# A change to a kernel

A Trainium2 kernel in raw Bass. Each change is traced through the code before it is run; then its result is given, and at the end why.

## The inputs

From the reference program:

~~~python
D_MODEL = 1024
BATCH = 1
SEQ = 256
DEPTH = 2
LRU_WIDTH = D_MODEL // 2
LRU_HEADS = 8
LRU_HEAD_DIM = LRU_WIDTH // LRU_HEADS
CONV_WIDTH = 4
LRU_C = 8.0
RWKV_WIDTH = D_MODEL // 2
RWKV_HEAD_DIM = 64
RWKV_HEADS = RWKV_WIDTH // RWKV_HEAD_DIM
DECAY_LORA = 64
AAA_LORA = 64
GATE_LORA = 128
RWKV_IN = 3 * RWKV_WIDTH + DECAY_LORA + AAA_LORA + GATE_LORA
EVEN_IN = 2 * LRU_WIDTH + RWKV_IN
GN_EPS = 64e-5
DIFF_HEAD_DIM = 64
DIFF_HEADS = D_MODEL // (2 * DIFF_HEAD_DIM)
DIFF_V_DIM = 2 * DIFF_HEAD_DIM
QKV_DIM = 2 * DIFF_HEADS * 2 * DIFF_HEAD_DIM + DIFF_HEADS * DIFF_V_DIM
ROPE_DIM = DIFF_HEAD_DIM // 4
ROPE_THETA = 500000.0
Q_BLOCK = 128
FFN_DIM = 2816
N_EXPERTS = 8
TOP_K = 2
EXPERT_DIM = 3584
RMS_EPS = 1e-6
F32 = jnp.float32
HEAD_DIM = 64
H_MLA = 8
H_MOBA = 8
MLA_WIDTH = H_MLA * HEAD_DIM
MOBA_WIDTH = H_MOBA * HEAD_DIM
D_MIX = MLA_WIDTH + MOBA_WIDTH
Q_LORA = 256
KV_LORA = 128
NOPE_DIM = 64
ROPE_DIM_2 = 32
V_DIM = HEAD_DIM
QK_DIM = NOPE_DIM + ROPE_DIM_2
def setup_inputs(seed=0):
    out = dict(first_inputs(seed))
    for name, value in second_inputs(seed + 1).items():
        if name != "x":
            out[name + "_2"] = value
    return out
def setup_inputs(seed=0):
    import zlib
    import numpy as np
    out = dict(_drawn_inputs(seed))
    spreads = {}
    factors = {'e_gate_a_b': 8.0,
     'e_gate_x_b': 8.0,
     'e_k_k': 5.003,
     'e_k_a': 2.867,
     'e_gn_w': 3.784,
     'e_gn_b': 3.861,
     'o_k_norm': 3.204,
     'o_lambda_q1': 2.719,
     'o_subln': 4.035,
     'norm_g_2': 8.0,
     'b_ada_2': 8.0,
     'mla_q_norm_g_2': 8.0,
     'mla_w_uq_2': 2.847,
     'mla_kv_norm_g_2': 8.0,
     'mla_q_g_2': 8.0,
     'mla_k_g_2': 8.0,
     'moba_q_g_2': 8.0,
     'moba_k_g_2': 8.0,
     'rel_bias_2': 4.944}
    for name, (base, spread) in spreads.items():
        noise = np.random.default_rng([zlib.crc32(name.encode()), seed]).standard_normal(out[name].shape)
        drawn = base * np.exp(spread * noise) if base else spread * noise
        out[name] = __import__('jax').numpy.asarray(drawn.astype(out[name].dtype))
    for name, factor in factors.items():
        out[name] = (out[name] * factor).astype(out[name].dtype)
    return out
~~~

## The kernel

This version passes the check below. Parts that the changes do not touch are left out, as marked.

~~~python
import math
from contextlib import ExitStack
import numpy as np
import concourse.bass as bass
from concourse import mybir
F32 = mybir.dt.float32
F32R = mybir.dt.float32r
I32 = mybir.dt.int32
U32 = mybir.dt.uint32
ALU = mybir.AluOpType
ACT = mybir.ActivationFunctionType
AX = mybir.AxisListType.X
P = 128
T = 256
TT = T // P
D = 1024
KD = D // P
BANK = 512
# ... lines 19 to 43 left out
W_O_UNITS = [(c, 0, m) for c in range(2) for m in range(2)]
# ... lines 45 to 101 left out
        self.bank = []
        self.index = {}
    def add(self, name, who, bank=None):
        self.index[name] = len(self.by)
        self.bank.append(len(self.by) % 8 if bank is None else bank)
        self.by.append(who)
# ... lines 108 to 113 left out
    def filled(self, name):
        return self.index[name] + 1
# ... lines 116 to 122 left out
def make_plan():
    plan = Plan()
    add = plan.add
# ... lines 126 to 181 left out
    last = len(FFN_CHUNKS) - 1
# ... lines 183 to 205 left out
    norm("mix1", 0)
    add(("Dn", last, 1, 1), "v")
    for u in (2, 3):
# ... lines 209 to 222 stand in the diff
    add(("mod", 2), "v", 4)
    for u in range(4):
        add(("qkT", u), "av"[u % 2], 2 + u)
    for c, j, m in QKV_UNITS:
        if j:
            chunk(c, m)
    for u in range(4, 8):
# ... lines 230 to 242 stand in the diff
        add(("oT", u), "v", 4 + u)
    for m in range(TT):
        add(("w_o", 0, m), "v", m)
    add(("w_o", 1, 0), "v", 2)
    for u in range(2):
        add(("moe", "xT", u), "av"[u], 4 + u)
    add(("w_o", 1, 1), "v", 3)
# ... lines 250 to 299 left out
PLAN = make_plan()
# ... lines 301 to 303 left out
        self.index = {}
# ... lines 305 to 308 left out
        self.before = []
# ... lines 310 to 320 left out
    def add(self, name, dims, src, fill, split=True):
        self.index[name] = len(self.rows)
        self.rows.append((name, dims, src, fill if not split else None))
        if split:
            self.place_next()
            self.split.append(name)
            if fill is None:
                self.firsts += 1
            self.used[name] = ("fill", fill) if fill is not None else ("half", self.firsts)
# ... lines 330 to 390 left out
NAMES = ["x", "positions", "e_ln_mix", "e_w_in", "e_conv_w", "e_conv_b", "e_gate_a_w", "e_gate_a_b",
         "e_gate_x_w", "e_gate_x_b", "e_lru_lambda", "e_shift_mu", "e_w0", "e_w2", "e_a0", "e_a2",
         "e_g2", "e_k_k", "e_k_a", "e_r_k", "e_gn_w", "e_gn_b", "e_w_out", "e_ln_ffn", "e_ffn_gate",
         "e_ffn_up", "e_ffn_down", "o_ln_mix", "o_w_qkv", "o_q_norm", "o_k_norm", "o_lambda_q1",
         "o_lambda_k1", "o_lambda_q2", "o_lambda_k2", "o_subln", "o_w_o", "o_ln_ffn", "o_router",
         "o_moe_gate", "o_moe_up", "o_moe_down", "c_2", "positions_2", "norm_g_2", "w_ada_2",
# ... lines 397 to 403 stand in the diff
ZV = ZQ + 1024
ZGB = ZV + 512
class Chain:
    def __init__(self, eng, own):
        self.eng, self.own, self.made = eng, own, {}
    def __call__(self, instruction, to=None):
        sem = self.own if to is None else to
# ... lines 411 to 413 left out
    def once_more(self, sem):
        self.made[sem.num] += 1
        self.eng.sem_inc(sem, 1)
def build(nc, I, consts, buckets, out):
# ... lines 418 to 420 left out
    with ctx:
        def sb(name, shape, dt=F32):
            return ctx.enter_context(nc.sbuf_tensor(name, shape, dt))
        def sem(name):
            return ctx.enter_context(nc.semaphore(name))
        X = sb("X", [P, TT, D])
# ... lines 427 to 430 left out
        YT = sb("YT", [P, KD, T])
# ... lines 432 to 442 left out
        bank = ctx.enter_context(nc.psum_tensor("bank", [P, 8 * BANK], F32))
        banks = [bank[:, i * BANK:(i + 1) * BANK] for i in range(8)]
        def R(at, n):
            assert at + n <= 25930
            return BIG[:, 12288 + at:12288 + at + n]
        def cst(name):
            at, n = WHERE[name]
            return CST[:, at:at + n]
# ... lines 451 to 454 left out
        def small(n):
            small_at[0] += n
            assert small_at[0] <= 768
            return SM[:, small_at[0] - n:small_at[0]]
        IDENT = cst("ident")
        filled = sem("bank_filled")
# ... lines 461 to 464 left out
        low_ready = sem("weight_half_low_ready")
# ... lines 466 to 526 left out
        qk_sums = sem("qk_sums_ready")
        qk_squares = sem("qk_squares_ready")
        qk_roots = sem("qk_roots_ready")
# ... lines 530 to 536 stand in the diff
        moe_in = sem("moe_input_ready")
        gap_ready = sem("router_gap_ready")
        gap_exp = sem("router_exp_ready")
# ... lines 540 to 561 left out
        def fill(pe, name):
            i = PLAN.index[name]
            before = PLAN.emptied_before(i)
            if before is not None:
                pe.wait_ge(emptied[before[0]], before[1])
            return banks[PLAN.bank[i]]
        def take(eng, name):
            eng.wait_ge(filled, PLAN.filled(name))
            return banks[PLAN.bank[PLAN.index[name]]]
        def wait_taken(eng, name):
            i = PLAN.index[name]
            who = PLAN.by[i]
            eng.wait_ge(emptied[who], sum(w == who for w in PLAN.by[:i + 1]))
# ... lines 575 to 579 left out
        def wait_used(eng, name):
            how, what = halves.used[name]
            if how == "fill":
                eng.wait_ge(filled, PLAN.filled(what))
# ... lines 584 to 592 left out
        def v3(ap, n):
            return ap.rearrange("p (a b) -> p a b", a=n)
# ... lines 595 to 632 left out
        GSQ = v3(R(9728, 1024), TT)
# ... lines 634 to 652 left out
        YEH, YEL = (split_part(f"expert_result_{part}", 12288 + 22528 + 1024 * j, 1024)
                    .rearrange("p (n c) -> p n c", n=2) for j, part in enumerate(("high", "low")))
        E_PT = v3(split_part("expert_places_transposed", 12288 + 24832, 256), TT)
        WM = {at: split_part(f"weights_at_{at}", at, HALF_TILE) for at in sorted({a for pair in halves.pairs for a in pair})}
        HTH, HTL = ([split_part(f"hidden_{part}{i}", 12288 + 20480 + 2048 * i + 1024 * j, 1024)
                     .rearrange("p (m k s) -> p m k s", m=TT, k=4) for i in range(2)]
                    for j, part in enumerate(("high", "low")))
        XTH = v3(split_part("x_high", 0, 2048, xn_base), KD)
        XTL = v3(split_part("x_low", 0, 2048, xt_base), KD)
        GMOE = R(24576, D)
        JUNK = YT[:, 4:6, :].rearrange("p a b -> p (a b)")
# ... lines 664 to 676 stand in the diff
        QK = v3(R(14144, 3072), TT)
        KV = v3(R(17216, 2048), TT)
        SQ2 = v3(R(19264, 3072), TT)
# ... lines 680 to 699 left out
        s_rs = [small(2) for _ in range(6)]
        s_half = small(16)
        s_l = [small(4) for _ in range(6)]
        s_omka = small(4)
        s_omm = small(CT_RW)
        s_kn = small(16)
        s_pl = small(16).rearrange("p (c k) -> p c k", c=4)
        s_mean = small(16)
        s_var = small(16)
        s_qk = small(64)
        s_ang = small(96)
# ... lines 711 to 722 stand in the diff
        s_ixf = small(16).rearrange("p (m e) -> p m e", m=TT)
        s_w = small(2 * TT)
        s_oh = small(2 * TT * NE).rearrange("p (k m e) -> p k m e", k=2, m=TT)
        s_mask = small(TT * NE).rearrange("p (m e) -> p m e", m=TT)
        combs = small(TT * (ITEMS + 1)).rearrange("p (m e) -> p m e", m=TT)
        places = small(TT * (ITEMS + 1)).rearrange("p (m e) -> p m e", m=TT)
        s_comb, comb_before = combs[:, :, 1:ITEMS + 1], combs
        s_place, place_next = places[:, :, 0:ITEMS], places[:, :, 1:ITEMS + 1]
        s_cnt = small(NE)
        s_over = small(NE)
# ... lines 733 to 790 left out
        def e_take(eng, it, name):
            eng.wait_ge(m_filled, it * E_N + (E_N + E_PLAN.index[name] + 1))
# ... lines 793 to 796 left out
        def e_tile_used(eng, it, q):
            kind, c, j = E_TILES[q]
            if kind == "Dn":
                eng.wait_ge(down_done, it * N_DOWN + E_DOWN.index((kind, c, j)) + 1)
            elif j == last_of(c):
                eng.wait_ge(m_filled, it * E_N + E_PLAN.index[(kind, c, halves_of(c) - 1)] + 1)
            else:
                eng.wait_ge(m_first, it * N_INNER + E_INNER.index((kind, c, j)) + 1)
# ... lines 805 to 822 left out
        def expert_loads(sp):
            sp.wait_ge(low_ready, halves.split.index(("w_o", 1, 1)) + 1)
            for q in range(RAW):
                e_load(sp, 0, q)
            sp.wait_ge(filled, PLAN.filled(("w_o", 1, 1)))
# ... lines 828 to 842 left out
        def bc(a, axis, shape):
            return a.unsqueeze(axis).broadcast_to(shape)
        @block.sync
        def _(sp):
            sp.dma_start(X[:, :, :], I["x"][0].rearrange("(m p) d -> p m d", p=P)).then_inc(x_loaded, 16)
            sp.dma_start(CST[:, 0:P], consts[:, 0:P]).then_inc(ident_loaded, 16)
            for i, (name, dims, src, fill_after) in enumerate(halves.rows):
# ... lines 850 to 854 left out
                elif i >= RAW:
                    before = halves.rows[i - RAW]
                    if before[3] is not None:
                        sp.wait_ge(filled, PLAN.filled(before[3]))
                    else:
                        sp.wait_ge(low_ready, halves.split.index(before[0]) + 1)
# ... lines 861 to 869 left out
        def _(pool):
# ... lines 871 to 873 left out
            def inverse_root(n):
                pool.wait_ge(mean_square, n + 1)
                g.tensor_tensor(out=s_rs[n], in0=s_ms[n], in1=s_half[:, 0:2], op=ALU.pow).then_inc(inverse_rms, 1)
# ... lines 877 to 881 left out
            def o_root(hf):
                pool.wait_ge(o_sums, hf + 1)
# ... lines 884 to 904 left out
            wait_taken(pool, "bias")
# ... lines 906 to 922 left out
            pool.wait_ge(filled, PLAN.filled(("Up", 0, 1)))
# ... lines 924 to 936 left out
        def _(pe):
            mm = nc.tensor.matmul
# ... lines 939 to 1007 left out
            def w_in(c, j):
                units = w_in_units(c)
# ... lines 1010 to 1013 left out
                for u in units:
                    b = w_in_banks[u]
                    for i in range(2):
                        w = slice((2 * (u % 2) + i) * P, (2 * (u % 2) + i + 1) * P)
                        for k in range(4):
                            x = 4 * j + k
                            end = k == 3 and i == 1
# ... lines 1021 to 1147 left out
            mm(b[0:NE, 0:BIAS_ROW], s_relb[0:32, :], BUCK[0:32, :], start=True, stop=True).then_inc(filled, 1)
# ... lines 1149 to 1241 left out
            def unit(name, j, m, signal_half=True):
                if j == 0:
                    open_banks[name, m] = fill(pe, name + (m,))
                b = open_banks[name, m]
                high, low = split_half(pe, name + (j,))
                t = slice(m * P, (m + 1) * P)
                for k in range(4):
                    x = 4 * j + k
                    signal = (filled if j else first_half_used if m else None) if k == 3 else None
                    three_passes(b, XTH[:, x, t], high[:, k, :], XTL[:, x, t], low[:, k, :], x == 0, x == KD - 1, signal)
            def qkv_unit(n):
                c, j, m = QKV_UNITS[n]
                unit(("qkv", c), j, m)
            def heads_to_channels(hf):
                pe.wait_ge(diff_ready, hf + 1)
                for u in range(4 * hf, 4 * hf + 4):
                    b = fill(pe, ("qkT", u))
                    for j in range(2):
                        at = u % 4 // 2 * D + (4 * hf + u % 2 * 2 + j) * P
                        for m in range(TT):
                            last = nc.tensor.transpose(b[:, (2 * j + m) * P:(2 * j + m + 1) * P],
                                                       QKVB[:, m, at:at + P], IDENT)
# ... lines 1264 to 1298 stand in the diff
                    b = fill(pe, ("oT", u))
                    for j in range(2):
                        for m in range(TT):
                            last = nc.tensor.transpose(b[:, (2 * j + m) * P:(2 * j + m + 1) * P],
                                                       OA[:, m, (2 * u + j) * P:(2 * u + j + 1) * P], IDENT)
# ... lines 1304 to 1306 left out
            heads_to_channels(0)
            for n in range(1, 12):
                qkv_unit(n)
# ... lines 1310 to 1326 stand in the diff
            wait_taken(pe, ("oT", 3))
            unit(("w_o", 0), 1, 0)
            unit(("w_o", 0), 1, 1)
            unit(("w_o", 1), 1, 0)
            wait_taken(pe, ("w_o", 0, 1))
            x_columns("moe", 0)
            unit(("w_o", 1), 1, 1)
            pe.wait_ge(filled, PLAN.filled(("w_o", 1, 1)))
# ... lines 1335 to 1370 left out
            def scattered(it):
                for n in range(2):
                    for m in range(TT):
# ... lines 1374 to 1376 left out
                        mm(b, E_PT[:, m, :], YEL[:, n, :], start=False, stop=True).then_inc(m_filled, 1)
# ... lines 1378 to 1456 left out
            for l in range(DEPTH2):
# ... lines 1458 to 1467 left out
                def scores(u):
                    g = u % 4
                    b = [fill(pe, ("pair", l, "scores", u, c)) for c in range(2)]
                    for m in range(TT):
                        q = slice(m * P, (m + 1) * P)
                        w = (m + 1) * P
                        for c in range(2):
                            if u < 4:
                                r = slice(64 * c, 64 * c + 64)
                                queries, keys = QKTB[r, g, q], QKTB[r, 4 + g, 0:w]
                            else:
                                queries, keys = QKT2[0:96, 2 * g + c, q], QKT2[0:96, 8 + 2 * g + c, 0:w]
                            done = mm(b[c][:, m * P:m * P + w], queries, keys, start=True, stop=True)
# ... lines 1481 to 1487 stand in the diff
                            last = nc.tensor.transpose(b[:, k * P:(k + 1) * P],
                                                       EE2[:, u % 2, c, k * P:(k + 1) * P], IDENT)
                        last.then_inc(filled, 1)
                def values(u):
                    g = u % 4
                    b = fill(pe, ("pair", l, "values", u))
                    wait_taken(pe, ("pair", l, "weightsT", u, 1))
                    for m in range(TT):
                        for c in range(2):
                            h = 2 * g + c
                            at = (2 * m + c) * 65
                            for k in range(m + 1):
                                v_ = MOBA_V[k][:, h, :] if u < 4 else KV[:, k, h * P + 63:(h + 1) * P]
                                last = mm(b[:, at:at + 65], PT2[:, u % 2, c, m + k, :], v_, start=k == 0, stop=k == m)
                    last.then_inc(filled, 1)
                def gated_to_channels(units):
                    pe.wait_ge(o_ready, 2 * l + (1 if units[0] else 2))
# ... lines 1505 to 1573 left out
        def _(v):
            V = Chain(v, v_done)
            d = nc.vector
            ev = emptied["v"]
            tt_, ts, stt = d.tensor_tensor, d.tensor_scalar, d.scalar_tensor_tensor
# ... lines 1579 to 1603 left out
            def x_out(tag, gain=None, shift=None, units=range(4)):
                for u in units:
                    b = take(v, tag + (u,))
                    x_lows[0] += 1
                    v.wait_ge(x_high, x_lows[0])
                    if gain is None:
                        d2 = slice(2 * u, 2 * u + 2)
                        V(tt_(XTL[:, d2, :], b.rearrange("p (g t) -> p g t", g=2), XTH[:, d2, :].bitcast(F32), SUB), ev)
                        continue
                    for k in range(2):
                        i = 2 * u + k
                        src = b[:, k * T:(k + 1) * T]
                        to = ev if k else None
                        if shift is None:
                            V(stt(XTL[:, i, :], src, gain(i), XTH[:, i, :].bitcast(F32), MUL, SUB), to)
                        else:
                            V(ts(XT[:, i, :], src, gain(i), shift(i), MUL, ADD))
                            V(tt_(XTL[:, i, :], XT[:, i, :], XTH[:, i, :].bitcast(F32), SUB), to)
# ... lines 1622 to 1690 left out
            def token_shift(c):
                units = w_in_units(c)
# ... lines 1693 to 1757 left out
            def lru_decay():
                wait_taken(v, ("lru_gate", 3))
                v.wait_ge(filled, PLAN.filled(("dY", LEVELS[-1], 3)))
# ... lines 1761 to 1828 left out
            sq = GSQ.rearrange("p m (h w) -> p (m h) w", w=64)
# ... lines 1830 to 1931 left out
            def low_to(name):
                low(halves.split.index(name) + 1 - lows[0])
            def tile(n):
                order = [("qkv", c, j) for c in QKV_ORDER for j in range(2)]
                return (order + [("w_o", c, j) for j in range(2) for c in range(2)])[n]
            for q in range(2):
                gain = GAINS[:, 64 * q:64 * q + 16]
                for i, (trig, half_) in enumerate(((48, 0), (0, 1), (48, 1), (0, 0))):
                    if (q, i) == (0, 0):
                        v.wait_ge(sines, 1)
# ... lines 1942 to 1948 stand in the diff
                V(d.reduce_sum(a, SQ[:, q].rearrange("p m (g w) -> p (m g) w", w=64), AX))
                if q:
                    V(ts(a, a, 1.0 / 64, 1e-6, MUL, ADD), diff_sums)
                else:
                    V(ts(a, a, 1.0, 64e-6, MUL, ADD), diff_sums)
            def turned(hf, q):
                x = QKVB[:, :, q * D + hf * BANK:q * D + (hf + 1) * BANK].rearrange("p m (g w) -> p m g w", w=64)
                x1, x2 = x[:, :, :, 0:8], x[:, :, :, 8:16]
                t = [ROT[:, i] for i in range(4)]
                for i, a in enumerate((x1, x2, x2, x1)):
                    V(tt_(t[i], a, bc(ROPE[:, q, :, i, :], 2, [P, TT, 8, 8]), MUL))
                V(tt_(x1, t[0], t[1], SUB))
                V(tt_(x2, t[2], t[3], ADD), diff_ready if q else None)
            def scaled(hf):
                v.wait_ge(diff_roots, 2 * hf + 2)
                keys = QKVB[:, :, D + hf * BANK:D + (hf + 1) * BANK].rearrange("p m (g w) -> p m g w", w=64)
                roots = v3(s_qk[:, 32 * hf + 16:32 * hf + 32], TT)
                V(tt_(keys, keys, bc(roots, 3, [P, TT, 8, 64]), MUL))
            def heads_out(hf):
# ... lines 1968 to 2000 stand in the diff
                o = OA[:, :, hf * BANK:(hf + 1) * BANK].rearrange("p m (g w) -> p m g w", w=P)
                V(tt_(o, o, bc(a, 3, [P, TT, 4, P]), MUL), o_scaled)
# ... lines 2003 to 2017 left out
            for i in range(8):
# ... lines 2019 to 2025 left out
                elif i == 4:
                    turned(1, 0)
                elif i == 6:
                    sums(1, 1)
            scaled(1)
            turned(1, 1)
            low_to(tile(13))
# ... lines 2033 to 2052 stand in the diff
                V(d.tensor_copy(GATE[0][:, n * BANK:(n + 1) * BANK], take(v, ("mod_gate", 0, n))), ev)
            x_out(("oT",), lambda i: s_subg, units=(2, 3))
            add_row(("w_o",), 0, 0)
            add_row(("w_o",), 0, 1)
            def router_columns(u):
                b = take(v, ("moe", "xT", u))
                for k in range(2):
                    V(ts(XT[:, 2 * u + k, :], b[:, k * T:(k + 1) * T], prm("o_ln_ffn", 2 * u + k), None, MUL),
                      ev if k else None)
# ... lines 2062 to 2095 left out
            def selected(column):
                for m in range(TT):
                    ts(PSEL[:, m, :], cst("count128"), 1.0, column(m), ADD, ALU.is_equal).then_inc(m_places, 1)
# ... lines 2099 to 2139 left out
            def result_added(it):
                for n in range(2):
                    for m in range(TT):
                        comb = comb_before[:, m, bass.ds(it, 1)]
                        x = X[:, m, n * BANK:(n + 1) * BANK]
                        stt(x, e_take(v, it, ("Y", m, n)), comb, x, MUL, ADD).then_inc(me, 1)
# ... lines 2146 to 2189 left out
            for l in range(DEPTH2):
# ... lines 2191 to 2249 left out
                def mla_scaled():
                    v.wait_ge(qk_squares, 3 * l + 3)
                    roots = v3(s_qk[:, 0:32], TT)
# ... lines 2253 to 2261 left out
                def masked(u):
                    g = u % 4
                    take(v, ("pair", l, "scores", u, 1))
                    at = 2 * (u % 2) * BANK
                    x = bank[:, at:at + 2 * BANK].rearrange("p (c k) -> p c k", c=2)[:, :, 0:3 * P]
                    if u < 4:
                        for first, w in ((0, P), (P, T)):
                            part = x[:, :, first:first + w]
                            V(stt(part, part, 0.125, BIAS[:, 2 * g:2 * g + 2, T - w:T], MUL, ADD))
                    else:
                        for first in (0, 2 * P):
# ... lines 2273 to 2279 stand in the diff
                    if u >= 4:
                        roots = v3(s_qk[:, 0:32], TT)[:, :, 2 * g:2 * g + 2].rearrange("p m c -> p c m")
                        V(tt_(nm[:, :, 0:2], nm[:, :, 0:2], roots, MUL), maxima)
                def values_out(u):
                    at = 512 * (u < 4) + 2 * (u % 4) * 64
                    b = take(v, ("pair", l, "values", u))[:, 0:260].rearrange("p (m c w) -> p m c w", m=TT, c=2)
                    rcb = s_rcb4[:, u % 2]
                    V(d.reciprocal(rcb, b[:, :, :, 0]))
                    V(tt_(O2[:, :, at:at + P].rearrange("p m (c w) -> p m c w", c=2), b[:, :, :, 1:65],
                          bc(rcb, 3, [P, TT, 2, 64]), MUL), ev)
# ... lines 2290 to 2347 left out
        def _(act):
            A = Chain(act, a_done)
            f = nc.scalar.activation
            ea = emptied["a"]
            def x_squares(n, half):
                for m in range(TT):
                    A(f(JUNK, X[:, m, half * BANK:(half + 1) * BANK], ACT.Square, scale=1.0 / 32,
                        accum_out=s_ss[n][:, half, m:m + 1]), squares if (half, m) == (1, 1) else None)
            def x_out(tag, gain=None, shift=None, units=range(4)):
                for u in units:
                    b = take(act, tag + (u,))
                    if gain is None:
                        A(f(XTH[:, 2 * u:2 * u + 2, :], b.rearrange("p (g t) -> p g t", g=2), ACT.Copy), x_high)
                        continue
                    for k in range(2):
                        i = 2 * u + k
                        A(f(XTH[:, i, :], b[:, k * T:(k + 1) * T], ACT.Copy if shift is None else ACT.Identity,
                            bias=0.0 if shift is None else shift(i), scale=gain(i)), x_high if k else None)
# ... lines 2366 to 2517 left out
            x_out(("mix1", "xT"), lambda i: prm("o_ln_mix", i), units=(2, 3))
            act.wait_ge(inverse_rms, 3)
            def high_to(name):
                high(halves.split.index(name) + 1 - highs[0])
            def tile(n):
# ... lines 2523 to 2529 stand in the diff
                A(f(SQ[:, q], QKVB[:, :, c * BANK:(c + 1) * BANK], ACT.Square), diff_squares)
            def heads_out(hf):
# ... lines 2532 to 2560 stand in the diff
            head_squares(0, 0)
            high_to(tile(6))
            qkv_out(2)
# ... lines 2564 to 2576 left out
                if i == 2:
                    head_squares(1, 0)
            high_to(tile(13))
# ... lines 2580 to 2598 stand in the diff
                b = take(act, ("moe", "xT", u))
                for k in range(2):
                    A(f(XT[:, 2 * u + k, :], b[:, k * T:(k + 1) * T], ACT.Copy, scale=prm("o_ln_ffn", 2 * u + k)),
                      ea if k else None)
            def highs_of(it):
                split = [0]
                def high_through(q):
                    for q in range(split[0], min(q + 1, N_SPLIT)):
                        act.wait_ge(m_loaded[q % E_SLOTS], it * (16 * TURNS) + 16 * (q // E_SLOTS + 1))
                        f(E_WH[q % E_SLOTS], half(q % E_SLOTS), ACT.Copy).then_inc(w_high, 1)
# ... lines 2609 to 2612 left out
            wait_taken(act, ("w_o", 0, 1))
            x_squares(3, 0)
            first_highs(0)
            wait_taken(act, ("w_o", 1, 1))
# ... lines 2617 to 2629 left out
            def x_high_part(take_bank):
                for u in range(2):
                    b = take_bank(u).rearrange("p (k s) -> p k s", k=4)
                    f(XGH[:, 4 * u:4 * u + 4, :], b, ACT.Copy).then_inc(xg_high, 1)
            def result_high(it):
                act.wait_ge(down_done, it * N_DOWN + N_DOWN)
                for n in range(2):
                    f(YEH[:, n, :], banks[E_BANKS + n][:, :], ACT.Copy).then_inc(ye_high, 1)
# ... lines 2638 to 2640 left out
            def item(it, high_through, first=False):
                def hidden_high(c):
                    for h in range(halves_of(c)):
                        b = e_take(act, it, ("hT", c, h)).rearrange("p (k s) -> p k s", k=4)
                        f(E_HTH[:, h], b, ACT.Copy).then_inc(xh_high, 1)
# ... lines 2646 to 2648 left out
                for c in range(EC):
# ... lines 2650 to 2658 left out
                    if c == 0:
                        high_through(e_at("G", 0) + 4)
                        b = e_take(act, it, "PT")[:, 0:T].rearrange("p (m t) -> p m t", m=TT)
                        f(E_PT, b, ACT.Copy).then_inc(me, 1)
# ... lines 2663 to 2680 left out
            for l in range(DEPTH2):
# ... lines 2682 to 2689 left out
                def z_out(c):
                    c0, n = (0, HEAD0) if c == 0 else (HEAD0 + (c - 1) * BANK, BANK)
                    if c == 4:
                        A(f(MOBA_V[0][:, :, 1:65], v3(take(act, ("z", l, c, 0)), 8), ACT.Copy), ea)
                        return
                    for m in range(TT if c in (1, 5) else 1):
                        A(f(ZB[:, m, c0:c0 + n], take(act, ("z", l, c, m))[:, 0:n],
                            ACT.Silu if c in (1, 5) else ACT.Copy), ea)
                def moba_squares(q):
                    wait_taken(act, ("z", l, 2 + q, 1))
# ... lines 2700 to 2706 stand in the diff
                        for m in range(TT):
                            at, w = 2 * (u % 2) * BANK + c * BANK + m * P, (m + 1) * P
                            q = 16 * m + 2 * g + c
                            A(f(EE2[:, u % 2, c, m * P:m * P + w], bank[:, at:at + w], ACT.Exp,
                                bias=s_nm3[:, u % 2, c, m:m + 1], scale=s_qk[:, q:q + 1] if u >= 4 else 1.0),
                              exps if (c, m) == (1, 1) else None)
                    act.sem_inc(emptied["e"], 2)
                def weights_out(u):
                    for c in range(2):
                        b = take(act, ("pair", l, "weightsT", u, c))[:, 0:3 * P].rearrange("p (k q) -> p k q", k=3)
                        if u >= 2 and c == 0:
                            act.wait_ge(filled, PLAN.filled(("pair", l, "values", u - 2)))
                        A(f(PT2[:, u % 2, c], b, ACT.Copy), ea)
# ... lines 2720 to 2778 left out
    for part in (PARAM_ROWS, PARAM_ROWS_2):
# ... lines 2780 to 2804 left out
~~~

## The check

Each version is built for the chip and then run in the instruction-level simulator with its race detector on. The run must end, and the outputs must be finite and agree with the reference within bounds. A version can fail by a data race, a semaphore race, a deadlock, NaN or inf, wrong values, a read of memory that it has not written, or a refusal by the build. The simulator fills memory that was never written with NaN and refuses most reads of bytes that still belong to an earlier tile.

## Change 1, to the kernel above

~~~diff
--- before.py
+++ after.py
@@ -209,14 +209,9 @@
         add(("mix1", "xT", u), "v", u)
     def chunk(c, m):
         add(("qkv", c, m), "av"[m], {0: 4, 4: 6}.get(c, 0) + m)
-    def scores(i):
+    def scores(u):
         for c in range(2):
-            add(("diff", "scores", i, c), "e", 2 + 2 * (i % 2) + c)
-    def outputs(i, end, first=0):
-        if i < end:
-            add(("diff", "weightsT", i), "a", 6)
-        if i > first:
-            add(("diff", "values", i - 1), "a", 7)
+            add(("diff", "scores", u, c), "e", 2 * (u % 2) + c)
     for c in QKV_ORDER[:3]:
         for m in range(TT):
             chunk(c, m)
@@ -230,13 +225,18 @@
         add(("qkT", u), "av"[u % 2], u - 2)
     scores(0)
     scores(1)
-    for i in range(17):
-        if i < 14:
-            scores(i + 2)
-        if i == 10:
-            for u in range(2):
-                add(("oT", u), "v", u)
-        outputs(i, 16)
+    for u in range(9):
+        if u < 6:
+            scores(u + 2)
+        if u < 8:
+            for c in range(2):
+                add(("diff", "weightsT", u, c), "a", 4 + c)
+        if u:
+            for m in range(TT):
+                add(("diff", "values", u - 1, m), "v", 6 + m)
+        if u == 7:
+            for i in range(2):
+                add(("oT", i), "v", i)
     for u in range(2):
         add(("mod_gate", 0, u), "v", 4 + u)
     for u in (2, 3):
@@ -397,7 +397,6 @@
          "b_ada_2", "w_in_2", "mla_q_norm_g_2", "mla_w_uq_2", "mla_kv_norm_g_2", "mla_w_ukv_2",
          "mla_q_g_2", "mla_k_g_2", "moba_q_g_2", "moba_k_g_2", "w_out_2", "rel_bias_2"]
 N_SMALL = 7
-DIFF_STEPS = [(h, m) for h in range(8) for m in range(TT)]
 UNITS = 8
 ZC, ZR, ZG = 256, 384, HEAD0
 ZQ = HEAD0 + 512
@@ -530,7 +529,7 @@
         qk_ready = sem("qk_ready")
         maxima = sem("score_maxima_ready")
         exps = sem("score_exps_ready")
-        weights = sem("weights_ready")
+        o_squares = sem("o_squares_ready")
         o_sums = sem("o_sums_ready")
         o_roots = sem("o_roots_ready")
         o_ready = sem("o_ready")
@@ -664,13 +663,13 @@
         PICK, PICKED = (JUNK[:, 24 * i:24 * i + 24].rearrange("p (j e) -> p j e", e=NE) for i in range(2))
         OVERFLOW = JUNK[:, 48:96].rearrange("p (j m e) -> p j m e", m=TT, e=NE)
         DIAG = v3(YT[:, 6, :], TT)
-        QKVB = v3(R(0, 6144), TT)
-        SQ = R(6144, 2048).rearrange("p (q m w) -> p q m w", q=2, m=TT)
+        QKVB = v3(R(0, 6160), TT)
+        DIFF_V = [QKVB[:, m, 2048:3080].rearrange("p (h w) -> p h w", w=P + 1) for m in range(TT)]
+        SQ = R(6160, 2048).rearrange("p (q m w) -> p q m w", q=2, m=TT)
         ROT = YT[:, 0:2, :].rearrange("p a b -> p (a b)").rearrange("p (i m g w) -> p i m g w", i=4, m=TT, w=8)
-        QKT = [v3(R(8192 + 2048 * i, 2048), 8) for i in range(2)]
-        EE = R(12288, 1024).rearrange("p (b c k) -> p b c k", b=2, c=2)
-        AT = R(13312, 512).rearrange("p (b k) -> p b k", b=2)
-        PT = R(13824, 512).rearrange("p (b k q) -> p b k q", b=2, k=2)
+        QKT = [v3(R(8208 + 2048 * i, 2048), 8) for i in range(2)]
+        EE = R(6160, 1536).rearrange("p (b c k) -> p b c k", b=2, c=2)
+        PT = R(12304, 1536).rearrange("p (b c k q) -> p b c k q", b=2, c=2, k=3)
         OA = v3(R(14336, 2048), TT)
         ROPE = R(25600, 128).rearrange("p (q m i w) -> p q m i w", q=2, m=TT, i=4)
         ZB = v3(R(0, TT * DIN2), TT)
@@ -711,12 +710,12 @@
         s_turn = small(48)
         s_posf = small(4)
         s_subg = small(1)
-        s_rcb = small(4).rearrange("p (b c) -> p b c", b=2)
+        s_sum0 = small(16).rearrange("p (m h) -> p m h", m=TT)
+        s_ratio = small(4).rearrange("p (b m) -> p b m", b=2)
+        s_eps = small(8).rearrange("p (m h) -> p m h", m=TT)
         s_lg = small(16).rearrange("p (m e) -> p m e", m=TT)
-        s_nm = small(4).rearrange("p (b c) -> p b c", b=2)
         s_nm3 = small(12).rearrange("p (b c k) -> p b c k", b=2, c=2)
         s_rcb4 = small(8).rearrange("p (b m c) -> p b m c", b=2, m=TT)
-        s_sm = small(4).rearrange("p (b c) -> p b c", b=2)
         s_lam = small(4)
         s_relb = small(8)
         s_mx = small(16).rearrange("p (m e) -> p m e", m=TT)
@@ -1264,35 +1263,33 @@
                     last.then_inc(filled, 1)
                 for u in (4 * hf + 2, 4 * hf + 3):
                     wait_taken(pe, ("qkT", u))
-            def scores(i):
-                h, m = DIFF_STEPS[i]
-                w = (m + 1) * P
-                qk = QKT[h // 4]
-                b = [fill(pe, ("diff", "scores", i, c)) for c in range(2)]
+            def scores(u):
+                qk = QKT[u // 4]
+                b = [fill(pe, ("diff", "scores", u, c)) for c in range(2)]
+                for m in range(TT):
+                    w = (m + 1) * P
+                    for c in range(2):
+                        r = slice(64 * c, 64 * c + 64)
+                        done = mm(b[c][:, m * P:m * P + w], qk[r, u % 4, m * P:(m + 1) * P], qk[r, 4 + u % 4, 0:w],
+                                  start=True, stop=True)
+                        if m:
+                            done.then_inc(filled, 1)
+            def weights_transposed(u):
+                pe.wait_ge(exps, u + 1)
                 for c in range(2):
-                    r = slice(64 * c, 64 * c + 64)
-                    mm(b[c][:, 0:w], qk[r, h % 4, m * P:(m + 1) * P], qk[r, 4 + h % 4, 0:w],
-                       start=True, stop=True).then_inc(filled, 1)
-            def weights_transposed(i):
-                m = DIFF_STEPS[i][1]
-                b = fill(pe, ("diff", "weightsT", i))
-                pe.wait_ge(weights, i + 1)
-                for k in range(m + 1):
-                    last = nc.tensor.transpose(b[:, k * P:(k + 1) * P], AT[:, i % 2, k * P:(k + 1) * P], IDENT)
-                last.then_inc(filled, 1)
-            def values(i):
-                h, m = DIFF_STEPS[i]
-                b = fill(pe, ("diff", "values", i))
-                wait_taken(pe, ("diff", "weightsT", i))
-                for k in range(m + 1):
-                    last = mm(b[:, 0:P], PT[:, i % 2, k, :], QKVB[:, k, 2048 + h * P:2048 + (h + 1) * P],
-                              start=k == 0, stop=k == m)
-                last.then_inc(filled, 1)
-            def outputs(i, end, first=0):
-                if i < end:
-                    weights_transposed(i)
-                if i > first:
-                    values(i - 1)
+                    b = fill(pe, ("diff", "weightsT", u, c))
+                    for k in range(3):
+                        last = nc.tensor.transpose(b[:, k * P:(k + 1) * P], EE[:, u % 2, c, k * P:(k + 1) * P], IDENT)
+                    last.then_inc(filled, 1)
+            def values(u):
+                wait_taken(pe, ("diff", "weightsT", u, 1))
+                for m in range(TT):
+                    b = fill(pe, ("diff", "values", u, m))
+                    for c in range(2):
+                        for k in range(m + 1):
+                            last = mm(b[:, c * (P + 1):(c + 1) * (P + 1)], PT[:, u % 2, c, m + k, :], DIFF_V[k][:, u, :],
+                                      start=k == 0, stop=k == m)
+                    last.then_inc(filled, 1)
             def o_to_channels(units):
                 pe.wait_ge(o_scaled, units[0] // 2 + 1)
                 for u in units:
@@ -1310,17 +1307,18 @@
             heads_to_channels(1)
             scores(0)
             scores(1)
-            for i in range(17):
-                if i < 14:
-                    scores(i + 2)
-                if i == 10:
+            for u in range(UNITS + 1):
+                if u < UNITS - 2:
+                    scores(u + 2)
+                if u < UNITS:
+                    weights_transposed(u)
+                if u:
+                    values(u - 1)
+                if u == 7:
                     o_to_channels((0, 1))
-                if i in (11, 12, 15, 16):
-                    if i == 11:
-                        wait_taken(pe, ("oT", 1))
-                    c, j, m = W_O_UNITS[(11, 12, 15, 16).index(i)]
-                    unit(("w_o", c), j, m)
-                outputs(i, 16)
+            wait_taken(pe, ("oT", 1))
+            for c, j, m in W_O_UNITS:
+                unit(("w_o", c), j, m)
             wait_taken(pe, ("mod", 2))
             mod_gate(0)
             o_to_channels((2, 3))
@@ -1481,7 +1479,7 @@
                             if m:
                                 done.then_inc(filled, 1)
                 def weights_transposed(u):
-                    pe.wait_ge(exps, 16 + UNITS * l + u + 1)
+                    pe.wait_ge(exps, UNITS * (l + 1) + u + 1)
                     for c in range(2):
                         b = fill(pe, ("pair", l, "weightsT", u, c))
                         for k in range(3):
@@ -1942,7 +1940,14 @@
                     V(tt_(ROPE[:, q, :, i, :], v3(s_ang[:, trig:trig + 16], TT),
                           bc(gain[:, 8 * half_:8 * half_ + 8], 1, [P, TT, 8]), MUL))
             def qkv_out(c):
-                V(ts(QKVB[:, 1, c * BANK:(c + 1) * BANK], take(v, ("qkv", c, 1)), s_rs[2][:, 1:2], None, MUL), ev)
+                b = take(v, ("qkv", c, 1))
+                if c >= 4:
+                    h = 4 * (c - 4)
+                    for m in range(TT):
+                        V(d.memset(DIFF_V[m][:, h:h + 4, 0:1], 1.0))
+                    V(ts(DIFF_V[1][:, h:h + 4, 1:], v3(b, 4), s_rs[2][:, 1:2], None, MUL), ev)
+                else:
+                    V(ts(QKVB[:, 1, c * BANK:(c + 1) * BANK], b, s_rs[2][:, 1:2], None, MUL), ev)
             def sums(hf, q):
                 v.wait_ge(diff_squares, 2 * hf + q + 1)
                 a = s_qk[:, 32 * hf + 16 * q:32 * hf + 16 * q + 16]
@@ -1968,33 +1973,41 @@
                 for u in (4 * hf + 1, 4 * hf + 3):
                     b = take(v, ("qkT", u)).rearrange("p (g t) -> p g t", g=2)
                     V(ts(QKT[hf][:, 2 * (u % 4):2 * (u % 4) + 2, :], b, prm("qk_columns", u % 4 // 2), None, MUL), ev)
-            def masked(i):
-                h, m = DIFF_STEPS[i]
-                w = (m + 1) * P
-                take(v, ("diff", "scores", i, 1))
-                at0 = (2 + 2 * m) * BANK
-                x = bank[:, at0:at0 + 2 * BANK].rearrange("p (c k) -> p c k", c=2)[:, :, 0:w]
-                if i >= 2:
-                    v.wait_ge(exps, i - 1)
-                V(tt_(x[:, :, w - P:w], x[:, :, w - P:w], bc(cst("future")[:, P:], 1, [P, 2, P]), ADD))
-                V(d.tensor_reduce(s_nm[:, i % 2, :], x, AX, ALU.max, negate=True))
-                at1 = 32 * (h // 4) + 8 * m + 2 * (h % 4)
-                V(tt_(s_nm[:, i % 2, :], s_nm[:, i % 2, :], s_qk[:, at1:at1 + 2], MUL), maxima)
-            def weighted(i):
-                m = DIFF_STEPS[i][1]
-                w = (m + 1) * P
-                v.wait_ge(exps, i + 1)
-                V(d.reciprocal(s_rcb[:, i % 2, :], s_sm[:, i % 2, :]))
-                V(tt_(s_rcb[:, i % 2, 1:2], s_rcb[:, i % 2, 1:2], s_lam[:, 2:3], MUL))
-                if i >= 2:
-                    v.wait_ge(filled, PLAN.filled(("diff", "weightsT", i - 2)))
-                a = AT[:, i % 2, 0:w]
-                V(ts(a, EE[:, i % 2, 0, 0:w], s_rcb[:, i % 2, 0:1], None, MUL))
-                V(stt(a, EE[:, i % 2, 1, 0:w], s_rcb[:, i % 2, 1:2], a, MUL, ADD), weights)
+            def masked(u):
+                take(v, ("diff", "scores", u, 1))
+                at0 = 2 * (u % 2) * BANK
+                x = bank[:, at0:at0 + 2 * BANK].rearrange("p (c k) -> p c k", c=2)[:, :, 0:3 * P]
+                for first in (0, 2 * P):
+                    part = x[:, :, first:first + P]
+                    V(tt_(part, part, bc(cst("future")[:, P:], 1, [P, 2, P]), ADD))
+                if u >= 2:
+                    v.wait_ge(exps, u - 1)
+                nm = s_nm3[:, u % 2]
+                V(d.tensor_reduce(nm, x.rearrange("p c (k t) -> p c k t", k=3), AX, ALU.max, negate=True))
+                V(tt_(nm[:, :, 1], nm[:, :, 1], nm[:, :, 2], ALU.min))
+                roots = v3(s_qk[:, 32 * (u // 4):32 * (u // 4) + 16], TT)[:, :, 2 * (u % 4):2 * (u % 4) + 2]
+                V(tt_(nm[:, :, 0:2], nm[:, :, 0:2], roots.rearrange("p m c -> p c m"), MUL), maxima)
+            def values_out(u):
+                take(v, ("diff", "values", u, 1))
+                o = bank[:, 6 * BANK:8 * BANK].rearrange("p (m x) -> p m x", m=TT)[:, :, 0:2 * (P + 1)]
+                o = o.rearrange("p m (c w) -> p m c w", c=2)
+                ratio = s_ratio[:, u % 2]
+                V(d.reciprocal(ratio, o[:, :, 1, 0]))
+                V(d.tensor_copy(s_sum0[:, :, u], o[:, :, 0, 0]))
+                V(stt(ratio, s_sum0[:, :, u], s_lam[:, 2:3], ratio, MUL, MUL))
+                out_u = OA[:, :, u * P:(u + 1) * P]
+                V(tt_(out_u, o[:, :, 1, 1:], bc(ratio, 2, [P, TT, P]), MUL))
+                V(tt_(out_u, o[:, :, 0, 1:], out_u, ADD), ev)
+                V.once_more(ev)
+            def squares_summed(u):
+                v.wait_ge(o_squares, u + 1)
+                sq = v3(JUNK[:, u % 2 * T:(u % 2 + 1) * T], TT)
+                V(d.reduce_sum(v3(s_mean, TT)[:, :, u], sq, AX))
             def o_sums_of(hf):
-                wait_taken(v, ("diff", "values", 8 * hf + 7))
                 a = v3(s_mean, TT)[:, :, 4 * hf:4 * hf + 4]
-                V(ts(a, a, 1.0 / P, 1e-6, MUL, ADD), o_sums)
+                s0 = s_sum0[:, :, 4 * hf:4 * hf + 4]
+                V(stt(s_eps, s0, 1e-6, s0, MUL, MUL))
+                V(stt(a, a, 1.0 / P, s_eps, MUL, ADD), o_sums)
             def o_norm(hf):
                 v.wait_ge(o_roots, hf + 1)
                 a = v3(s_mean, TT)[:, :, 4 * hf:4 * hf + 4]
@@ -2033,20 +2046,25 @@
             qkv_out(QKV_ORDER[5])
             heads_out(1)
             masked(0)
-            for i in range(16):
-                if i < 15:
-                    masked(i + 1)
-                weighted(i)
-                if i == 8:
+            masked(1)
+            for u in range(UNITS + 1):
+                if u < UNITS - 2:
+                    masked(u + 2)
+                if u == 7:
+                    o_norm(0)
+                if u >= 3:
+                    squares_summed(u - 3)
+                if u == 6:
                     o_sums_of(0)
-                elif i == 9:
-                    o_norm(0)
-                elif i == 10:
-                    x_out(("oT",), lambda i: s_subg, units=(0, 1))
-                elif i == 11:
+                if u:
+                    values_out(u - 1)
+                if u == 6:
                     low_to(tile(14))
-                elif i == 12:
+                elif u == 7:
                     low_to(tile(15))
+            x_out(("oT",), lambda i: s_subg, units=(0, 1))
+            squares_summed(6)
+            squares_summed(7)
             o_sums_of(1)
             o_norm(1)
             for n in range(2):
@@ -2273,7 +2291,7 @@
                             part = x[:, :, first:first + P]
                             V(tt_(part, part, bc(cst("future")[:, P:], 1, [P, 2, P]), ADD))
                     if u >= 2:
-                        v.wait_ge(exps, 16 + UNITS * l + u - 1)
+                        v.wait_ge(exps, UNITS * (l + 1) + u - 1)
                     nm = s_nm3[:, u % 2]
                     V(d.tensor_reduce(nm, x.rearrange("p c (k t) -> p c k t", k=3), AX, ALU.max, negate=True))
                     V(tt_(nm[:, :, 1], nm[:, :, 1], nm[:, :, 2], ALU.min), maxima if u < 4 else None)
@@ -2523,7 +2541,12 @@
                 order = [("qkv", c, j) for c in QKV_ORDER for j in range(2)]
                 return (order + [("w_o", c, j) for j in range(2) for c in range(2)])[n]
             def qkv_out(c):
-                A(f(QKVB[:, 0, c * BANK:(c + 1) * BANK], take(act, ("qkv", c, 0)), ACT.Copy, scale=s_rs[2][:, 0:1]), ea)
+                b = take(act, ("qkv", c, 0))
+                if c >= 4:
+                    h = 4 * (c - 4)
+                    A(f(DIFF_V[0][:, h:h + 4, 1:], v3(b, 4), ACT.Copy, scale=s_rs[2][:, 0:1]), ea)
+                else:
+                    A(f(QKVB[:, 0, c * BANK:(c + 1) * BANK], b, ACT.Copy, scale=s_rs[2][:, 0:1]), ea)
             def head_squares(hf, q):
                 c = 2 * q + hf
                 wait_taken(act, ("qkv", c, 1))
@@ -2532,29 +2555,28 @@
                 for u in (4 * hf, 4 * hf + 2):
                     b = take(act, ("qkT", u)).rearrange("p (g t) -> p g t", g=2)
                     A(f(QKT[hf][:, 2 * (u % 4):2 * (u % 4) + 2, :], b, ACT.Copy, scale=prm("qk_columns", u % 4 // 2)), ea)
-            def exponentials(i):
-                h, m = DIFF_STEPS[i]
-                w = (m + 1) * P
-                act.wait_ge(maxima, i + 1)
-                if i >= 2:
-                    act.wait_ge(weights, i - 1)
-                at1 = 32 * (h // 4) + 8 * m + 2 * (h % 4)
+            def exponentials(u):
+                act.wait_ge(maxima, u + 1)
+                if u >= 2:
+                    act.wait_ge(filled, PLAN.filled(("diff", "weightsT", u - 2, 1)))
                 for c in range(2):
-                    at0 = (2 + 2 * m + c) * BANK
-                    A(f(EE[:, i % 2, c, 0:w], bank[:, at0:at0 + w], ACT.Exp, bias=s_nm[:, i % 2, c:c + 1],
-                        scale=s_qk[:, at1 + c:at1 + c + 1], accum_out=s_sm[:, i % 2, c:c + 1]), exps if c else None)
+                    for m in range(TT):
+                        at0, w = (2 * (u % 2) + c) * BANK + m * P, (m + 1) * P
+                        q = 32 * (u // 4) + 8 * m + 2 * (u % 4) + c
+                        A(f(EE[:, u % 2, c, m * P:m * P + w], bank[:, at0:at0 + w], ACT.Exp,
+                            bias=s_nm3[:, u % 2, c, m:m + 1], scale=s_qk[:, q:q + 1]),
+                          exps if (c, m) == (1, 1) else None)
                 act.sem_inc(emptied["e"], 2)
-            def weights_out(i):
-                m = DIFF_STEPS[i][1]
-                b = take(act, ("diff", "weightsT", i))
-                if i >= 2:
-                    act.wait_ge(filled, PLAN.filled(("diff", "values", i - 2)))
-                A(f(PT[:, i % 2, 0:m + 1, :], b[:, 0:(m + 1) * P].rearrange("p (k q) -> p k q", q=P), ACT.Copy), ea)
-            def values_out(i):
-                h, m = DIFF_STEPS[i]
-                b = take(act, ("diff", "values", i))[:, 0:P]
-                A(f(JUNK[:, 0:P], b, ACT.Square, accum_out=s_mean[:, 8 * m + h:8 * m + h + 1]))
-                A(f(OA[:, m, h * P:(h + 1) * P], b, ACT.Copy), ea)
+            def weights_out(u):
+                for c in range(2):
+                    b = take(act, ("diff", "weightsT", u, c))[:, 0:3 * P].rearrange("p (k q) -> p k q", k=3)
+                    if u >= 2 and c == 0:
+                        act.wait_ge(filled, PLAN.filled(("diff", "values", u - 2, 1)))
+                    A(f(PT[:, u % 2, c], b, ACT.Copy), ea)
+            def head_out_squares(u):
+                wait_taken(act, ("diff", "values", u, 1))
+                sq = v3(JUNK[:, u % 2 * T:(u % 2 + 1) * T], TT)
+                A(f(sq, OA[:, :, u * P:(u + 1) * P], ACT.Square), o_squares)
             high_to(tile(4))
             qkv_out(0)
             high_to(tile(5))
@@ -2580,19 +2602,19 @@
             qkv_out(QKV_ORDER[5])
             heads_out(1)
             exponentials(0)
-            for i in range(17):
-                if i < 15:
-                    exponentials(i + 1)
-                if i == 10:
-                    x_out(("oT",), lambda i: s_subg, units=(0, 1))
-                if i < 16:
-                    weights_out(i)
-                if i:
-                    values_out(i - 1)
-                if i == 9:
+            for u in range(UNITS):
+                if u < UNITS - 1:
+                    exponentials(u + 1)
+                weights_out(u)
+                if u >= 2:
+                    head_out_squares(u - 2)
+                if u == 5:
                     high_to(tile(14))
-                elif i == 11:
+                elif u == 6:
                     high_to(tile(15))
+            head_out_squares(6)
+            x_out(("oT",), lambda i: s_subg, units=(0, 1))
+            head_out_squares(7)
             x_out(("oT",), lambda i: s_subg, units=(2, 3))
             assert halves.split[highs[0]] == ("z", 0, 0, 0)
             def router_columns(u):
@@ -2700,7 +2722,7 @@
                     A(f(MSQ[q], ZB[:, :, ZQ + 512 * q:ZQ + 512 * q + 512], ACT.Square), qk_squares if q else None)
                 def exponentials(u):
                     g = u % 4
-                    act.wait_ge(maxima, 16 + UNITS * l + u + 1)
+                    act.wait_ge(maxima, UNITS * (l + 1) + u + 1)
                     if u >= 2:
                         act.wait_ge(filled, PLAN.filled(("pair", l, "weightsT", u - 2, 1)))
                     for c in range(2):
~~~

### Trace

1. The hunks in order.
- Plan: scores go to banks 0-3 by head, `weightsT` (u, c) to banks 4-5 ("a"), `values` (u, m) to banks 6-7, now "v"; `oT` 0 and 1 are added at u == 7.
- `DIFF_STEPS` goes; semaphore `weights` becomes `o_squares`.
- Buffers: `QKVB` 6160, `DIFF_V` with 129 columns per head, `SQ`, `QKT`, `EE` and `PT` moved.
- Small tiles: `s_sum0`, `s_ratio`, `s_eps` in, `s_rcb`, `s_nm`, `s_sm` out.
- PE: scores, transposes and values per head; `W_O_UNITS` after the loop.
- Later `exps` and `maxima` bases become `UNITS * (l + 1)`.
- Vector: ones column, `masked`, `values_out`, `squares_summed`, new loop order.
- ACT: unnormalised exponentials, `weights_out`, `head_out_squares`, new loop order.

2. Space. `v3(R(0, 6160), TT)` gives 3080 columns per m; 2048:3080 is 1032 = 8 x 129. `SQ` is 6160-8208, `QKT` 8208-10256 and 10256-12304, `PT` 12304-13840, `OA` 14336-16384. Of these, `EE`, 6160-7696, lies on `SQ` alone. Small tiles: out 4+4+4 = 12, in 16+4+8 = 28, so 16 columns (64 bytes) are added under an assert of 768. The earlier total is in omitted lines, so it is not formed here.

3. Does `EE` overwrite `SQ` while it is read? The first exponential waits `maxima` >= 1. That comes from `masked(0)`, which follows `sums(1, 1)`, the last reader, on Vector. `Chain` keeps counts, but the body of its `__call__` is mostly omitted; the place where it waits cannot be read. Vector's FIFO and the dependence of `scaled(1)` on roots made from those sums order the read before the signal.

4. Are all bytes of the 129-column values written? `qkv_out(c)` for c = 4 sets h = 0 and for c = 5 h = 4. Vector memsets column 0 for both m and writes 1: for m = 1; ACT writes 1: for m = 0. Every byte of heads 0-7 is covered. The memset is fp32 in SBUF, which is legal.

5. Scores and weights indices. For m = 0, columns 0:128; for m = 1, 128:384, in both the matmul and `EE`. Three blocks are transposed, and `PT[..., m + k, :]` picks 0, then 1 and 2. The diagonal blocks are 0 and 2, as `for first in (0, 2 * P)` masks. The max for m = 1 merges blocks 1 and 2 through `ALU.min` of negated maxima. These agree.

6. Values in PSUM. c = 0 takes columns 0:129, c = 1 takes 129:258, within 512. Group c = 0 is finished before c = 1 starts with `start=k == 0`; the Trainium skill's page on PSUM says that a start clears the bits of the bank, not its data. The finished sums remain.

7. Arithmetic. With sums s0, s1, `values_out` makes o0 + (s0·lam/s1)·o1, which is s0 times the wanted head. The norm uses mean square plus 1e-6·s0², from `V(stt(s_eps, s0, 1e-6, s0, MUL, MUL))`. The scale cancels. Vector operations on PSUM have one PSUM tensor input each: `OA`, `s_sum0` and `ratio` are SBUF.

8. Later counters: `exps` and `maxima` now rise 8 times here, once per head, so layer l starts at 8(l + 1). Both `exps` waits and the `maxima` wait were changed alike.

9. Could the loop itself stall? At Vector u = 6, `squares_summed(3)` needs `head_out_squares(3)`, which ACT issues at its u = 5 after `exponentials(6)`; that needs `masked(6)`, issued at Vector u = 4. At u = 7, `o_norm(0)` precedes `values_out(6)`, and PE asks for `o_scaled` only after `values(6)`. No circle shows. Whether `high_to(tile(15))` needs a half that `W_O_UNITS` frees, now only after the loop, depends on the omitted placement of halves; it is undecided.

10. Counting "v". A wait counts plan entries: `eng.wait_ge(emptied[who], sum(w == who for w in PLAN.by[:i + 1]))`. Let X be the count after (values, 6, 1). The plan's u = 7 trip adds values 6 and then `oT` 0 and 1, giving X+1 and X+2; its u = 8 trip adds values 7, giving X+3 and X+4. PE fills in that same order, so `filled` agrees.

11. In which order does Vector empty them? Its loop runs to u = 8 with `if u: values_out(u - 1)`, so `values_out(7)` is inside the loop. `x_out(("oT",), lambda i: s_subg, units=(0, 1))` stands after the loop. `values_out` increments `ev` twice: `V(tt_(out_u, o[:, :, 0, 1:], out_u, ADD), ev)` and `V.once_more(ev)`. Thus X+1 and X+2 come from values 7, and X+3 and X+4 from `oT` 0 and 1. The plan has the two pairs the other way round.

12. Who relies on X+2? PE after its loop: `wait_taken(pe, ("oT", 1))`, then `unit(("w_o", c), j, m)`. The wait is met by `values_out(7)`, before Vector's `x_out` has written `XTL[:, 0:4, :]`. The units with j = 0 read exactly `XTL[:, x, t]` for x = 0..3.

13. Does another wait close it? `fill(pe, ("w_o", 0, 0))` takes bank 0, whose previous entry is `oT` 0 at X+1, also met early; w_o (0, 1) takes bank 1 at X+2. So PE may also write banks 0 and 1 while Vector (and ACT) still read the transposes there. `split_half` is keyed by the weight tile, not by `XTL`. PE has no printed wait on `x_high` here.

14. Is it harmless in time? Vector must run four operations of 256 columns after the second increment, while PE needs only that increment. Both sides become ready at the same event, with nothing between them.

15. The other users of swapped counts: `head_out_squares(7)` waits X+4, which here means after `x_out`; ACT's own `x_out` comes before it, so `x_high` is available and there is only delay. `oT` 2 and 3 in banks 6 and 7 wait X+3 and X+4, after values 7 is really emptied.

16. Forecast. The swapped emptied counts leave PE's first w_o matmuls unordered with Vector's `XTL` writes and its reads of banks 0 and 1, on every schedule. That outranks the undecided placement of weight halves. A data race should be reported.

Verdict before the run: it fails with a data race (chance of passing: 4 in 100).

### Result

The version failed with a data race.

~~~text
RaceCondition: Single-core race (core 0)
READ(x_high_95) without proper synchronization with prior op WRITE(x_high_95) which is Activation instruction #292, but this READ is only synchronized with Activation instructions through #290.
Prior Instruction I-11079 : ACT Activation wait:S[bank_filled]>=276 out=[dt.float32r@x_high_95_set:[[2048, 128], [1, 256]]] in=[dt.float32@bank_set:[[4096, 128], [1, 256]], 0, dt.float32@SM_set+382:[[768, 128], [1, 1]], 0] func=ActivationFunctionType.Copy  update:S[scalar_done]++1
Current Instruction I-3871 :  PE Matmult wait:S[weight_half_low_ready]>=65 out=[dt.float32@bank_set:[[4096, 128], [1, 512]]] in=[dt.float32r@weights_at_28672_87_set:[[2048, 128], [1, 512]], dt.float32r@x_high_95_set:[[2048, 128], [1, 128]]] start_tensor_calc=True stop_tensor_calc=False tile_size=(128, 128) tile_position=(0, 0) 
~~~

## Trying a fix

Steps 11 to 13 found this: PE's `Matmult` I-3871 reads `x_high_95`, the high twin of step 12's `XTL`. It is synchronized only through Activation #290, while the `Copy` I-11079 is #292. A repair must make Vector empty `oT` 0 and 1 before values 7.

~~~diff
--- before.py
+++ after.py
@@ -2063,5 +2063,5 @@
                 elif u == 7:
                     low_to(tile(15))
-            x_out(("oT",), lambda i: s_subg, units=(0, 1))
+                    x_out(("oT",), lambda i: s_subg, units=(0, 1))
             squares_summed(6)
             squares_summed(7)
~~~

Vector now gives X+1 and X+2 from `x_out` and X+3 and X+4 from `values_out(7)`, as planned. Its `x_high` wait also orders ACT's copies before PE. No circle shows: ACT's `x_out` needs only `head_out_squares(6)`, and PE's transposes need `o_norm(0)`. No count or space total changes. The omitted `Chain` body and a fault hidden behind this race remain the risks, so a pass is likely. Chance of passing: 80 in 100.

The patched version passed the check.

The pass confirms that Vector's emptied counts and `oT` 0 and 1 now agree; the patched version was not run on a chip. It cures the fault; `values_out(7)` now follows `x_out` and its `x_high` wait. The forecast's "needs only `head_out_squares(6)`" is false: ACT's `x_out` also waits for PE's transposes, by `take(act, tag + (u,))`. The "must" before the patch is too strict as well: moving `oT` 0 and 1 behind values 7, both in the plan and in PE's loop, would also make the two orders agree (not run).

## Why change 1 failed

The rule is in the code: `wait_taken` counts plan entries per engine, so a waited count proves an entry emptied only if the engine has emptied that entry by the time it reaches that count. Before the change the values entries counted under "a", and Vector's `x_out` ran inside its loop at `i == 10`, so no values entry could stand in for `oT`. A chip could be harmed too (not run): PE may overwrite banks 0 and 1 under Vector's reads, a collision that the Trainium skill's PSUM page calls an unarbitrated error.

The trace in hindsight. Steps 10 to 13 decided it and hold on a recount. The trace put Vector's `XTL` and banks 0 and 1 first; the message names ACT's `XTH`, exposed by the same swapped count. Step 14 is wrong that both sides become ready at the same event: Vector's `x_out` also waits for `filled` and for ACT's `x_high`, so it can become ready after PE.

The patched version's pass settles two doubts as far as the simulator goes: the small-tile total of step 2 fits its assert, and `high_to(tile(15))` does not stall, which step 9 left undecided because the placement of halves is not printed. Step 3 could not read the `Chain` body and argued from Vector's order and the roots; no run reported a race on `EE` and `SQ`. No second fault showed.

To carry over. When a change moves entries into an engine's emptied count, or reorders the plan or the engine's own emptying, list the plan's order beside the order in which that engine really issues its increments, loop tail included, and check what each waited value then proves.
